# A change to a kernel

A Trainium2 kernel in raw Bass. Each change is traced through the code before it is run; then its result is given, and at the end why.

## The inputs

From the reference program:

~~~python
D_MODEL = 1024
BATCH = 1
SEQ = 512
DEPTH = 2
MEM_LEN = 256
ROPE_THETA = 10000.0
EPS = 1e-6
Q_BLOCK = 128
MAX_POS_OFFSET = 4096
DIFF_HEADS = 8
DIFF_HEAD_DIM = 64
DIFF_V_DIM = 2 * DIFF_HEAD_DIM
DIFF_QK_W = DIFF_HEADS * 2 * DIFF_HEAD_DIM
DIFF_V_W = DIFF_HEADS * DIFF_V_DIM
MLA_HEADS = 8
MLA_Q_LORA = 384
MLA_KV_LORA = 256
MLA_NOPE_DIM = 64
MLA_ROPE_DIM = 32
MLA_V_DIM = 64
MLA_QK_DIM = MLA_NOPE_DIM + MLA_ROPE_DIM
MLA_V_W = MLA_HEADS * MLA_V_DIM
CROSS_HEADS = 4
CROSS_HEAD_DIM = 128
CROSS_W = CROSS_HEADS * CROSS_HEAD_DIM
N_BRANCHES = 3
D_FF = 4 * D_MODEL
IN_SIZES = (DIFF_QK_W, DIFF_QK_W, DIFF_V_W, MLA_Q_LORA, MLA_KV_LORA + MLA_ROPE_DIM, CROSS_W, N_BRANCHES * D_MODEL)
IN_WIDTH = sum(IN_SIZES)
D_MIX = D_MODEL
W_GROUP = D_MIX // 4
HEAD_DIM = 64
ROT_DIM = HEAD_DIM // 4
ROPE_THETA_2 = 500000.0
DSA_HEADS = W_GROUP // HEAD_DIM
IDX_HEADS = 8
IDX_DIM = 32
IDX_ROT = IDX_DIM // 4
DSA_TOPK = 256
NSA_HEADS = W_GROUP // HEAD_DIM
CMP_LEN = 32
def setup_inputs(seed=0):
    out = dict(first_inputs(seed))
    for name, value in second_inputs(seed + 1).items():
        if name != "x":
            out[name + "_2"] = value
    return out
def setup_inputs(seed=0):
    import zlib
    import numpy as np
    out = dict(_drawn_inputs(seed))
    spreads = {}
    factors = {'g_mix': 4.753,
     'b_gate': 8.0,
     'diff_q_gain': 8.0,
     'diff_k_gain': 7.863,
     'diff_lambda': 3.702,
     'diff_out_gain': 7.744,
     'mla_qa_gain': 8.0,
     'mla_kva_gain': 8.0,
     'mla_q_gain': 8.0,
     'mla_k_gain': 8.0,
     'mem_gain': 8.0,
     'cross_q_gain': 8.0,
     'cross_k_gain': 8.0,
     'g_mlp': 2.876,
     'pe_cmp_2': 64.0,
     'norm_w_2': 4.89,
     'w_cmp_k_2': 8.0,
     'w_cmp_v_2': 3.893,
     'pool_scale_2': 8.0}
    for name, (base, spread) in spreads.items():
        noise = np.random.default_rng([zlib.crc32(name.encode()), seed]).standard_normal(out[name].shape)
        drawn = base * np.exp(spread * noise) if base else spread * noise
        out[name] = __import__('jax').numpy.asarray(drawn.astype(out[name].dtype))
    for name, factor in factors.items():
        out[name] = (out[name] * factor).astype(out[name].dtype)
    return out
~~~

## The kernel

This version passes the check below. Parts that the changes do not touch are left out, as marked.

~~~python
from contextlib import ExitStack
import math
import numpy as np
import concourse.bass as bass
from concourse import mybir
F32 = mybir.dt.float32
BF16 = mybir.dt.bfloat16
F32R = mybir.dt.float32r
I32 = mybir.dt.int32
ALU = mybir.AluOpType
ACT = mybir.ActivationFunctionType
AX = mybir.AxisListType
P = 128
SEQ, D, DEPTH, MEM = 512, 1024, 2, 256
TT = SEQ // P
KC = D // P
W512 = 512
# ... lines 18 to 22 left out
QLORA, KVLORA = 384, 256
# ... lines 24 to 26 left out
LATW = QLORA + KVLORA + MROPE
HD2, IH, ID, TOPK = 64, 8, 32, 128
NCMP, CLEN, CSTR = 31, 32, 16
ROT, IROT = 16, 8
A_Q, A_K, A_V, A_QI, A_KI, A_WI = 0, 256, 320, 384, 640, 672
A_W = 680
Z_AGATE, Z_B, Z_BGATE, Z_C = 680, 936, 1588, 1844
B_Q, B_KC, B_VC, B_KS, B_VS, B_KW, B_VW, B_G = 0, 256, 320, 384, 448, 512, 576, 640
B_W = 652
SLOTS = 4
PARTS = 2
# ... lines 38 to 43 stand in the diff
    def __init__(self, groups):
        self.groups = groups
        self.names = list(groups)
        hosts = [n for n in self.names if "inside" not in groups[n] and "beside" not in groups[n]]
        self.half = {n: k % 2 for k, n in enumerate(hosts)}
# ... lines 49 to 52 left out
    def emptied(self, name):
        upto = self.names[:self.index(name) + 1]
        return (sum(self.groups[n]["by"] == "act" for n in upto),
                sum(self.groups[n]["by"] == "dve" for n in upto))
def program(nc, io, out):
    ctx = ExitStack()
    with ctx:
# ... lines 60 to 69 left out
            "ht": [sb(f"h_feature_major_{n}", [P, KC, SEQ], F32R) for n in ("high", "low")],
            "ring": sb("weight_ring", [P, SLOTS, W512]),
            "parts": sb("weight_parts", [P, PARTS, 2, W512], F32R),
# ... lines 73 to 89 left out
        for name, where, at, chunks, width in (("memt", "outs_at", 4096, KC, MEM), ("ot", "arena_at", 0, 16, SEQ),
                                               ("ut", "arena_at", 0, 16, SEQ), ("latt", "outs_at", 0, 5, SEQ),
                                               ("mrg", "outs_at", 0, KC, SEQ)):
# ... lines 93 to 95 left out
        m["ps"] = ctx.enter_context(nc.psum_tensor("ps", [P, 8, W512], F32))
# ... lines 97 to 134 left out
        self.nc, self.io, self.m = nc, io, m
# ... lines 136 to 171 left out
            v.scalar_tensor_tensor(view(m["arena"], t * D, D), rows, 1.0, rows, ALU.mult, ALU.mult,
                                   accum_out=m["x_squares"][:, 0, t:t + 1])
# ... lines 174 to 200 left out
        for k, shift in ((0, 0.25), (1, 0.0)):
# ... lines 202 to 233 left out
    "mem_normed", "cross_normed", "latent_normed", "diff_roped", "mla_roped", "mla_scales",
    "outs_ready", "merging_done", "merged_high", "merged", "left_turned", "left_split",
# ... lines 236 to 242 stand in the diff
    def __init__(self, layer):
        self.layer, self.program = layer, {}
# ... lines 245 to 254 left out
class Layer:
    def __init__(self, nc, m, s, groups, layer, prev):
        self.nc, self.m, self.s, self.groups, self.layer, self.prev = nc, m, s, groups, layer, prev
        self.order = Order(groups)
        self.slabs = slabs_of(groups)
        self.slab_at = {key: n for n, key in enumerate(self.slabs)}
        self.last = [None, None]
        self.highs = 0
        self.high_by_act = ()
        self.first_wait = {}
    def banks(self, name):
        k = self.order.half[name]
        return self.m["ps"][:, 4 * k + (2 if "beside" in self.groups[name] else 0):4 * k + 4, :]
    def last_before(self, n, of):
        return max(k for k in range(len(self.prev.slabs)) if k % of == n % of)
    def load_slabs(self, sp, between=None):
        for n, (name, k) in enumerate(self.slabs):
# ... lines 272 to 274 left out
            if n >= SLOTS:
                sp.wait_ge(self.s["slab_split"], n - SLOTS + 1)
# ... lines 277 to 283 stand in the diff
    def parts_of(self, n):
        g = self.groups[self.slabs[n][0]]
        width = g["cols"][1] * per_slab(g)
        return (self.m["ring"][:, n % SLOTS, 0:width],) + tuple(self.m["parts"][:, n % PARTS, j, 0:width] for j in range(2))
    def wait_slab(self, eng, n):
        eng.wait_ge(self.s["slab_landed"][n % SLOTS], 16 * (n // SLOTS + 1))
        if n >= PARTS:
            self.wait_used(eng, n - PARTS)
        elif self.prev:
            self.prev.wait_used(eng, self.last_before(n, PARTS))
    def wait_used(self, eng, n):
        name, k = self.slabs[n]
        last_of = lambda x: self.groups[x]["chunks"] - per_slab(self.groups[x])
        if k == last_of(name):
            eng.wait_ge(self.s["banks_full"], self.order.index(name) + 1)
        else:
            eng.wait_ge(self.s["parts_free"], sum(c < last_of(x) for x, c in self.slabs[:n + 1]))
    def split_slabs(self, pool, between=None):
        for n, (name, k) in enumerate(self.slabs):
            if between and (name, k) in between:
                between[name, k]()
            raw, high, low = self.parts_of(n)
            if n not in self.high_by_act:
                self.wait_slab(pool, n)
                self.nc.gpsimd.tensor_tensor(high, raw, self.m["zero"][:].broadcast_to([P, raw.shape[1]]),
                                             ALU.add).then_inc(self.s["slab_high"], 1)
            pool.wait_ge(self.s["slab_high"], n + 1)
            self.nc.gpsimd.tensor_tensor(low, raw, high.bitcast(F32), ALU.subtract).then_inc(self.s["slab_split"], 1)
    def write_slab_highs(self, act, numbers):
        for n in numbers:
            raw, high, _ = self.parts_of(n)
            self.wait_slab(act, n)
            act.wait_ge(self.s["slab_high"], n)
            self.nc.scalar.activation(high, raw, ACT.Copy).then_inc(self.s["slab_high"], 1)
    def emptied(self, eng, name):
        a, d = self.order.emptied(name)
        if a and not self.groups[name].get("alone"):
            eng.wait_ge(self.s["act_emptied"], a)
        if d:
            eng.wait_ge(self.s["dve_emptied"], d)
    def begin(self, pe, name):
        half = self.order.half[name]
        if "beside" not in self.groups[name]:
            if self.last[half]:
                self.emptied(pe, self.last[half])
            elif self.prev:
                self.prev.emptied(pe, self.prev.last[half])
# ... lines 331 to 337 stand in the diff
            def scores():
                self.emptied(pe, first)
                A.scores(lo)
                A.scores(lo + 1)
            self.project(pe, *before_turns, {4: scores})
        else:
            self.emptied(pe, first)
        parts = [(0, A.scores), (3, A.turn), (4, A.weight)]
        for i in range(lo, hi + 1):
            if i == lo + 3:
                self.emptied(pe, max(self.last, key=self.order.index))
            A.round(i, lo, hi, parts, ahead)
# ... lines 350 to 356 stand in the diff
    def project(self, pe, name, act, before=None):
        self.begin(pe, name)
        g, banks, parts = self.groups[name], self.banks(name), self.m["parts"]
        width, chunks, at = g["cols"][1], g["chunks"], g.get("at", 0)
        per = per_slab(g)
        for k in range(0, chunks, per):
            n = self.slab_at[name, k]
            if before and k in before:
                before[k]()
            tiles = g.get("tiles", TT) if g["major"] == "token" else width // P
            if "by_tile" in g and k + per == chunks:
                self.last_slab_by_tile(pe, g, n, k, banks, act).then_inc(self.s["banks_full"], 1)
                break
            for i, (a, b) in enumerate(((0, 0), (1, 0), (0, 1))):
# ... lines 371 to 377 stand in the diff
                        if g["major"] == "token":
                            last = self.nc.tensor.matmul(banks[:, t, 0:width], h[:, cut], w, **ends)
                        else:
                            last = self.nc.tensor.matmul(banks[:, t, :], w[:, cut], h, **ends)
            last.then_inc(self.s["banks_full" if k + per == chunks else "parts_free"], 1)
    def last_slab_by_tile(self, pe, g, n, k, banks, act):
# ... lines 384 to 390 stand in the diff
        return last
    def turn(self, pe, name, tiles, per_bank=W512):
        self.begin(pe, name)
        banks = self.banks(name)
        for bank, col, src in tiles:
            width = src.shape[1]
            dst = banks[0:width, bank, col:col + P]
# ... lines 398 to 401 left out
        last.then_inc(self.s["banks_full"], 1)
    def turn_rows(self, pe, names, rows, normed):
        for name in names:
            self.begin(pe, name)
        for t, (signal, count) in enumerate(normed):
            pe.wait_ge(self.s[signal], count)
# ... lines 408 to 426 left out
            v.tensor_tensor(x[:, :, 0:W512], self.banks(name), x[:, :, 0:W512], ALU.add).then_inc(self.s["dve_emptied"], 1)
# ... lines 428 to 479 left out
    def full(self, eng, name):
        eng.wait_ge(self.s["banks_full"], self.order.index(name) + 1)
    def write_high(self, name, pieces):
        self.full(self.nc.scalar, name)
        for high, low, src, gain in pieces:
            self.nc.scalar.activation(high, src, ACT.Copy, scale=gain).then_inc(self.s["high_written"], 1)
    def write_low(self, name, pieces, per_bank=1):
        for i, (high, low, src, gain) in enumerate(pieces):
# ... lines 488 to 495 left out
    def round(self, i, lo, hi, parts, ahead=0):
# ... lines 497 to 508 left out
        pe, a, last = self.nc.tensor, self.units[u], None
# ... lines 510 to 521 left out
        src = self.m["ps"][:, 2 * (u % 2):2 * (u % 2) + 2, 0:32 * a["tiles"]].rearrange("p j (t n) -> p j t n", n=32)[:, :, :, 0:a["width"]]
        out = a["stats"][:, 0]
        v.tensor_reduce(out, src, AX.X, ALU.max, negate=True)
# ... lines 525 to 531 left out
        r, p_ = a["stats"][:, 1], self.by_tile(u)
# ... lines 533 to 538 left out
        v.tensor_tensor(r, r, a["gate"], ALU.mult)
# ... lines 540 to 542 left out
        pe, a, last = self.nc.tensor, self.units[u], None
# ... lines 544 to 546 left out
        p_ = self.by_tile(u)
# ... lines 548 to 552 left out
        pe, a, last = self.nc.tensor, self.units[u], None
# ... lines 554 to 610 left out
        blocks, rows = max(1, a["n"] // P), min(P, a["n"])
# ... lines 612 to 661 left out
                last = v.tensor_scalar(p_, p_, r[:, j:j + 1], a["gate"][:, j:j + 1], ALU.mult, ALU.mult)
# ... lines 663 to 672 left out
        last = dve.tensor_reduce(out, self.m["ps"][:, 2 * (u % 2):2 * (u % 2) + 2, 0:a["n"]],
                                 AX.X, ALU.max, negate=True)
# ... lines 675 to 694 left out
        rows, width = min(P, a["n"]), max(P, a["n"])
        if "tiles" in a:
            rows, width = a["width"], P * a["tiles"]
# ... lines 698 to 703 left out
def view(buf, at, *shape):
    size = int(np.prod(shape))
    names = "abcd"[:len(shape)]
    flat = buf[:, at:at + size]
    if len(shape) == 1:
        return flat
    return flat.rearrange(f"p ({' '.join(names)}) -> p {' '.join(names)}",
                          **{n: x for n, x in zip(names[1:], shape[1:])})
class Columns:
    def __init__(self, buf):
        self.buf, self.at = buf, 0
# ... lines 715 to 719 left out
def bc(ap, shape, *axes):
    for a in axes:
        ap = ap.unsqueeze(a)
    return ap.broadcast_to(list(shape))
def block_one(nc, io, m, s, layer, prev):
    tok = lambda w, c0, width, chunks=KC, by="act", **kw: dict(w=w, cols=(c0, width), chunks=chunks, major="token", by=by, **kw)
    feat = lambda w, c0, chunks=KC, by="act", **kw: dict(w=w, cols=(c0, W512), chunks=chunks, major="feature", by=by, **kw)
    turned, parts = dict(by="act"), dict(by="dve")
    w_in = io["w_in"]
# ... lines 729 to 751 left out
        half, b = int(name[-2]) if name[0] != "o" else 0, int(name[-1])
# ... lines 753 to 758 left out
    for half in range(2):
# ... lines 760 to 767 left out
        for half in range(2):
            groups[f"down{f}{half}"] = tok(io["w_mlp2"], half * W512, W512, FF // P // 2, by="dve", row0=f * FF // 2,
                                         **(dict(by_tile=True) if f and half else {}))
    L = Layer(nc, m, s, groups, layer, prev)
    full = L.full
# ... lines 773 to 775 left out
    L.high_by_act = set(highs_mem) | {L.slab_at[name, 0] + k for name in led for k in range(KC)}
    start = m["opening"]
    x, ht, arena, outs, ps, ident = m["x"], m["ht"], m["arena"], m["outs"], m["ps"], m["ident"]
# ... lines 779 to 795 left out
    gated, merging = (m[n][:, 0:2].rearrange("p a b n -> p (a b) n") for n in ("probs", "probs_t"))
# ... lines 797 to 821 left out
    FINISHED = U2 + MH // 2
# ... lines 823 to 841 left out
    A = Attention(nc, m, s, units)
    assert U3 == len(units)
    one = lambda name: io[name][layer:layer + 1]
# ... lines 845 to 864 left out
    def four(name, dst, at, gains, width=SEQ):
# ... lines 866 to 880 left out
    if True:
# ... lines 882 to 1016 left out
            def empty(name, dst, tiles=4, width=W512):
                full(act, name)
                a.activation(dst, L.banks(name)[:, 0:tiles, 0:width], ACT.Copy).then_inc(emptied, 1)
# ... lines 1020 to 1201 left out
        def _(dve):
# ... lines 1203 to 1411 left out
                    v.tensor_tensor(ot[1][:, chunk, :], ps[:, units[u]["bank"], :], ot[0][:, chunk, :].bitcast(F32),
                                    ALU.subtract).then_inc(s["finished"], 1)
# ... lines 1414 to 1428 left out
                    v.tensor_tensor(merging if b == 0 else gated, L.banks(name), g, ALU.mult).then_inc(s["dve_emptied"], 1)
# ... lines 1430 to 1453 left out
            for f in range(2):
                for j in range(ups):
                    L.highs += 1
                    dve.wait_ge(s["high_written"], L.highs)
                    v.tensor_tensor(ut[1][:, 4 * j:4 * j + 4, :], rect[(f * ups + j) % 2], ut[0][:, 4 * j:4 * j + 4, :].bitcast(F32),
                                    ALU.subtract).then_inc(s["dve_emptied"], 1)
# ... lines 1460 to 1475 left out
def block_two(nc, io, m, s, layer, prev):
    w_in, x, ht, arena, outs, ps, ident = io["w_in_2"], m["x"], m["ht"], m["arena"], m["outs"], m["ps"], m["ident"]
# ... lines 1478 to 1502 stand in the diff
    kst, kwt = ar.take(SEQ), ar.take(SEQ)
    kcv_at = ar.at
    kcv = ar.take(SEQ)
    blocks = ar.take(CLEN, NCMP)
# ... lines 1507 to 1513 stand in the diff
    dup = ar.take(4, TT, P)
    fm = view(outs, 0, 16, SEQ)
    hn = view(outs, 0, TT, D)
    junk = view(arena, 0, TT, D)
    mixed = ht
    wcmp = m["probs_t"][:].rearrange("p a b (j e) -> p (a b j) e", e=HD2)
    tmp = m["probs"][:].rearrange("p a b n -> p (a b n)")
    c = Columns(m["small"])
    norm_w, conv_w, pool_s, pe_t = c.take(KC), c.take(3, 2), c.take(2), c.take(CLEN)
    rope2 = c.take(TT, 24)
    rope_cmp = c.take(ROT)
    pool_w, inv_count = c.take(2, P), c.take(2, SEQ)
    tile_stats = c.take(2, 2, 2, TT)
    st_h, sg, top8 = c.take(TT), c.take(TT, 12), c.take(8)
    units = []
    rows = (slice(0, 64), slice(64, 128))
    for p2 in range(2):
        gates = sg[:, :, 6 * p2:6 * p2 + 6].rearrange("p i (j k) -> p k j i", j=2)
        shared = dict(pair=p2, bank=6 + p2, room=0, chunk=2 + p2)
        units.append(dict(shared, kind=0, i=0, n=TT * NCMP, tiles=TT, width=NCMP, mask=(m["cmp16"], 0), last=False,
                          q=[qbt[r, p2, :] for r in rows], k=[kcmpt[r, :] for r in rows], v=[vcmp[0:NCMP, 0:HD2]] * 2,
                          gate=gates[:, 0], stats=tile_stats[:, p2]))
# ... lines 1536 to 1552 left out
    A = Attention(nc, m, s, units)
    U = len(units)
    index = [(i, quad) for i in range(1, TT) for quad in range(2)]
    one = lambda name: io[name][layer:layer + 1]
# ... lines 1557 to 1566 left out
    n_small = 16 * len(small)
# ... lines 1568 to 1573 left out
    if True:
        @block.sync
        def _(sp):
            def load_gain():
                L.emptied(sp, "b_t0")
                sp.dma_start(gain, io["final_norm_w_2"].partition_broadcast(P)).then_inc(s["gain_landed"], 16)
            L.load_slabs(sp, {("wo0", 0): load_gain} if final else {})
            if final:
                for t in range(TT):
                    sp.wait_ge(s["left_out"], t + 1)
                    sp.wait_ge(s["right_out"], t + 1)
                    sp.dma_start(io["out"][0, t * P:(t + 1) * P, :], y[:, t, :]).then_inc(s["stored"], 16)
                sp.wait_ge(s["stored"], 16 * TT)
# ... lines 1587 to 1644 stand in the diff
                for r in range(4):
                    last = t_.matmul(L.banks(name)[:, r, 0:(i + 1) * P], qit[32 * r:32 * r + 32, quad, i * P:(i + 1) * P],
                                     kit[32 * r:32 * r + 32, 0:(i + 1) * P], start=True, stop=True)
                last.then_inc(s["banks_full"], 1)
            def turn_a(k):
                pe.wait_ge(s["a_ready"], 1)
                if k == 0:
                    L.turn(pe, "a_t0", [(b, t * P, src) for t in range(TT) for b, src in enumerate(
                        (za[:, t, 0:P], za[:, t, P:2 * P], dup[:, 0, t, :], dup[:, 1, t, :]))])
# ... lines 1654 to 1660 stand in the diff
                else:
                    L.turn(pe, "b_t1", [(0, t * P, zb[:, t, B_KC:B_KC + P]) for t in range(TT)])
            def turn_cmp():
                pe.wait_ge(s["cmp_ready"], 1)
                L.begin(pe, "cmp_t")
                t_.matmul(L.banks("cmp_t")[:, 0, 0:NCMP], kcmp[0:NCMP].rearrange("p a e -> p (a e)"), ident[0:NCMP, 0:NCMP],
                          start=True, stop=True).then_inc(s["banks_full"], 1)
# ... lines 1668 to 1694 stand in the diff
            a = nc.scalar
            done = s["act_emptied"]
            def load_small(which):
                with nc.allow_non_contiguous_dma("vectors of a layer, four bytes each"):
                    for dst, src in which:
                        act.dma_start(dst, src).then_inc(s["small_loaded"], 16)
            load_small(small[:1])
            def empty(name, pieces):
                full(act, name)
                for dst, src, func, scale in pieces:
                    last = a.activation(dst, src, func, scale=scale)
                last.then_inc(done, 1)
            def relu_of(w):
                i, quad = index[w]
                n, name = (i + 1) * P, f"ix{i}{quad}"
                full(act, name)
                if i >= 2:
                    act.wait_ge(s["index_added"], i - 1)
                a.activation(relu[:, quad, :, 0:n], L.banks(name)[:, :, 0:n], ACT.Relu, scale=ID ** -0.5).then_inc(done, 1)
                a.drain()
                for r in range(4):
                    h = A_WI + 4 * quad + r
                    last = a.activation(relu[:, quad, r, 0:n], relu[:, quad, r, 0:n], ACT.Copy, scale=za[:, i, h:h + 1])
                last.then_inc(s["index_relu"], 1)
# ... lines 1719 to 1721 left out
            act.wait_ge(s["small_loaded"], 16)
            for k in range(2):
                L.write_high(f"h_t{k}", split[k])
            act.wait_ge(s["w_small"], 1)
# ... lines 1726 to 1756 stand in the diff
            L.write_slab_highs(act, highs_out)
# ... lines 1758 to 1760 left out
            def left_out(t):
                act.wait_ge(s["row_ready"], t + 1)
                a.activation(y[:, t, 0:W512], x_gained[:, t, :], ACT.Copy, scale=st_h[:, t:t + 1]).then_inc(s["left_out"], 1)
# ... lines 1764 to 1775 left out
        def _(dve):
# ... lines 1777 to 1788 left out
            def rotate_heads(buf, at, heads, width, half, table):
                hv = buf[:, :, at:at + heads * width].rearrange("p t (h d) -> p t h d", h=heads)
                shape = (TT, heads, half)
                cs = [bc(rope2[:, :, table + k * half:table + (k + 1) * half], (P,) + shape, 2) for k in range(2)]
                rotate(hv[:, :, :, 0:half], hv[:, :, :, half:2 * half], cs[0], cs[1], shape)
            L.row_scales(dve, st_h)
            L.norm_even(dve, st_h, 1, x, hn)
            v.memset(pool_w, 0.0).then_inc(s["w_small"], 1)
            dve.wait_ge(s["small_loaded"], 16)
            for k in range(2):
                L.write_low(f"h_t{k}", split[k])
            dve.wait_ge(s["small_loaded"], n_small)
# ... lines 1801 to 1804 left out
            for t in range(TT):
# ... lines 1806 to 1819 stand in the diff
                by_key = relu.rearrange("p a r n -> p n (a r)")
                v.tensor_reduce(work[:, 0:n - P], by_key[:, 0:n - P, :], AX.X, ALU.add)
                v.tensor_reduce(score[:, n - P:n], by_key[:, n - P:n, :], AX.X, ALU.add).then_inc(s["index_added"], 1)
                v.drain()
                v.tensor_tensor(work[:, n - P:n], score[:, n - P:n], m["causal"][:], ALU.add)
                v.drain()
                def take():
                    v.max(top8, work[:, 0:n])
                    v.drain()
                    v.match_replace(work[:, 0:n], top8, work[:, 0:n], MARK)
                    v.drain()
                def close_choice():
                    take()
                    v.tensor_scalar(chosen[:, i, 0:n], work[:, 0:n], MARK, NEG, ALU.not_equal, ALU.mult).then_inc(s["chosen"], 1)
                rounds = [take] * (TOPK // 8 - 1) + [close_choice]
                for r in rounds[:len(rounds) - later]:
# ... lines 1836 to 1852 stand in the diff
                if unit["closing"]:
                    dve.wait_ge(s["weighted"], n + 1)
                    chunk, new = unit["chunk"], fresh[unit["pair"]]
                    v.tensor_tensor(new, ps[:, unit["bank"], :], fm[:, chunk, :], ALU.mult)
                    v.drain()
                    v.tensor_copy(mixed[0][:, chunk, :], new)
                    v.drain()
# ... lines 1860 to 1877 stand in the diff
                return
# ... lines 1879 to 1896 left out
                v.tensor_tensor(cols, L.banks("wo1")[:, t, :], cols, ALU.add).then_inc(s["x_added"], 1)
# ... lines 1898 to 1901 left out
def constants():
# ... lines 1903 to 1921 left out
    inv_count = np.stack([np.repeat(per_channel[2 * k:2 * k + 2], 64, axis=0) for k in range(2)], axis=1)
# ... lines 1923 to 1934 left out
    arrays, io = {}, {}
# ... lines 1936 to 1938 left out
        io[name] = nc.dram_tensor(f"in_{name}", a.shape, mybir.dt.from_np(a.dtype), kind="ExternalInput").ap()
# ... lines 1940 to 1943 left out
~~~

## The check

Each version is built for the chip and then run in the instruction-level simulator with its race detector on. The run must end, and the outputs must be finite and agree with the reference within bounds. A version can fail by a data race, a semaphore race, a deadlock, NaN or inf, wrong values, a read of memory that it has not written, or a refusal by the build. The simulator fills memory that was never written with NaN and refuses most reads of bytes that still belong to an earlier tile. The race detector takes semaphore waits and drains, with what follows from them, as order. Queue order serves between TensorE's matmuls and transposes, except in the row-tile case below; on another engine it does not order a compute instruction's write after an earlier compute instruction's read, whatever the distance. It also counts as data races, when nothing orders them, two engines on one PSUM bank and 32-partition quadrant, reads included; two matmuls from different row tiles of one tiling mode into one bank and quadrant; and two Pool instructions in which different Q7 cores both read or both write the same 16 partitions, the cores being counted from each operand's start partition. A wait on an engine's compute instruction covers its earlier compute instructions. Most reads of SBUF or PSUM bytes last written under another tensor's name are refused, padding included.

## Change 1, to the kernel above

~~~diff
--- before.py
+++ after.py
@@ -38,6 +38,8 @@
 LATER = 4
 def per_slab(g):
     return 2 if g["cols"][1] == W512 // 2 and g["chunks"] % 2 == 0 else 1
+def chunk_of(g, k):
+    return g["order"][k] if "order" in g else k
 def slabs_of(groups):
     return [(name, k) for name, g in groups.items() if g.get("w") is not None for k in range(0, g["chunks"], per_slab(g))]
 class Order:
@@ -236,7 +238,7 @@
 )
 TWO_SEMS = (
     "index_relu", "index_added", "a_ready", "b_ready", "blocks_ready", "cmp_ready", "chosen", "pooled",
-    "w_small", "pool_mixed", "gated",
+    "w_small", "pool_high", "mixers_done", "gated",
     "gain_landed", "left_gained", "rooted", "row_ready", "left_out", "right_out", "stored",
 )
 class Programs:
@@ -277,7 +279,7 @@
             elif self.prev:
                 sp.wait_ge(self.prev.s["slab_split"], self.last_before(n, SLOTS) + 1)
             c0, width = g["cols"]
-            r0, per = g.get("row0", 0) + k * P, per_slab(g)
+            r0, per = g.get("row0", 0) + chunk_of(g, k) * P, per_slab(g)
             src = g["w"][self.layer:self.layer + 1, r0:r0 + per * P, c0:c0 + width]
             sp.dma_start(self.m["ring"][:, n % SLOTS, 0:per * width].rearrange("p (k n) -> p k n", k=per),
                          src.rearrange("a (k p) n -> p (a k) n", p=P)).then_inc(self.s["slab_landed"][n % SLOTS], 16)
@@ -331,7 +333,7 @@
         self.last[half] = name
         if half in self.first_wait:
             pe.wait_ge(*self.first_wait.pop(half))
-    def attend(self, pe, A, lo, hi, before_turns=None, projection=None, finished=None, every=1):
+    def attend(self, pe, A, lo, hi, before_turns=None, projection=None, finished=None, every=1, made={}):
         ahead, first = 0, self.last[0]
         if before_turns:
             ahead = 2
@@ -350,7 +352,7 @@
         self.first_wait = {0: (self.s["exped"], hi), 1: (self.s["finished"], finished or hi)}
         tail = [lambda i=i: A.round(i, lo, hi, parts) for i in (hi + 1, hi + 2, hi + 3)]
         if projection:
-            self.project(pe, *projection, {1 + every * k: f for k, f in enumerate(tail)})
+            self.project(pe, *projection, made | {1 + every * k: f for k, f in enumerate(tail)})
         else:
             for f in tail:
                 f()
@@ -371,7 +373,7 @@
                 if i != 1:
                     pe.wait_ge(self.s["slab_split" if b else "slab_high"], n + 1)
                 for j in range(per):
-                    w, h = parts[:, n % PARTS, b, j * width:(j + 1) * width], act[a][:, at + k + j, :]
+                    w, h = parts[:, n % PARTS, b, j * width:(j + 1) * width], act[a][:, at + chunk_of(g, k + j), :]
                     ends = dict(start=k + j == 0 and i == 0, stop=k + j == chunks - 1 and i == 2)
                     for t in range(tiles):
                         cut = slice(t * P, (t + 1) * P)
@@ -384,7 +386,7 @@
         pe.wait_ge(self.s["slab_split"], n + 1)
         for t in range(TT):
             for i, (a, b) in enumerate(((0, 0), (1, 0), (0, 1))):
-                w, h = self.m["parts"][:, n % PARTS, b, 0:W512], act[a][:, g.get("at", 0) + k, t * P:(t + 1) * P]
+                w, h = self.m["parts"][:, n % PARTS, b, 0:W512], act[a][:, g.get("at", 0) + chunk_of(g, k), t * P:(t + 1) * P]
                 last = self.nc.tensor.matmul(banks[:, t, 0:W512], h, w, start=False, stop=i == 2)
             if t < TT - 1:
                 last.then_inc(self.s["tile_full"], 1)
@@ -1478,25 +1480,26 @@
     tok = lambda w, c0, width, by="act": dict(w=w, cols=(c0, width), chunks=KC, major="token", by=by)
     feat = lambda c0, width=W512: dict(w=w_in, cols=(c0, width), chunks=KC, major="feature", by="act")
     turned, by_dve = dict(by="act"), dict(by="dve")
-    wo = lambda half: tok(io["w_out_2"], half * W512, W512, "dve")
+    wo = lambda half: dict(tok(io["w_out_2"], half * W512, W512, "dve"), order=(4, 5, 6, 7, 2, 3, 0, 1))
     groups = {
         "h_t0": by_dve, "h_t1": by_dve,
         "za0": tok(w_in, 0, A_W // 2), "za1": tok(w_in, A_W // 2, A_W // 2),
-        "zb0": tok(w_in, Z_B, B_W // 2),
-        "a_t0": dict(turned, inside="zb1"), "a_t1": dict(turned, inside="zb1"), "zb1": tok(w_in, Z_B + B_W // 2, B_W // 2),
-        "ix10": dict(turned, inside="ag"), "ix11": dict(turned, inside="ag"), "ag": feat(Z_AGATE, 256),
-        "b_t0": dict(turned, inside="f0"), "b_t1": dict(turned, inside="f0"),
+        "a_t0": dict(turned, inside="f2"), "a_t1": dict(turned, inside="f2"), "f2": feat(Z_C + 2 * W512),
+        "ix10": dict(turned, inside="f0"), "ix11": dict(turned, inside="f0"),
         "ix20": dict(turned, inside="f0"), "ix21": dict(turned, inside="f0"), "f0": feat(Z_C),
-        "ix30": dict(turned, inside="bg"), "ix31": dict(turned, inside="bg"), "bg": feat(Z_BGATE, 256), "cmp": turned,
-        "f1": feat(Z_C + W512),
-        "cmp_t": dict(turned, inside="f2"), "f2": feat(Z_C + 2 * W512),
-        "pool": by_dve, "wo0": wo(0), "wo1": dict(wo(1), by_tile=True),
+        "ix30": dict(turned, inside="f1"), "ix31": dict(turned, inside="f1"), "f1": feat(Z_C + W512),
+        "zb0": tok(w_in, Z_B, B_KS),
+        "b_t1": dict(turned, inside="zb1"), "cmp": dict(turned, inside="zb1"), "zb1": tok(w_in, Z_B + B_KS, B_W - B_KS),
+        "pool": dict(by_dve, inside="ag"), "b_t0": dict(turned, inside="ag"), "ag": feat(Z_AGATE, 256),
+        "cmp_t": dict(turned, inside="bg"), "bg": dict(feat(Z_BGATE, 256), beside="ag"),
+        "wo0": wo(0), "wo1": dict(wo(1), by_tile=True),
     }
     L = Layer(nc, m, s, groups, layer, prev)
     full = L.full
     wo0 = L.slab_at["wo0", 0]
-    highs_out = range(wo0 + PARTS, wo0 + 2 * KC)
-    L.high_by_act = set(highs_out)
+    highs_out = range(wo0 + 4, wo0 + 2 * KC)
+    zb0 = L.slab_at["zb0", 0]
+    L.high_by_act = set(range(zb0, wo0)) | set(highs_out)
     ar = Columns(arena)
     za, zb = ar.take(TT, A_W), ar.take(TT, B_W)
     qat, kat, qit, kit, qbt = ar.take(2, SEQ), ar.take(SEQ), ar.take(2, SEQ), ar.take(SEQ), ar.take(2, SEQ)
@@ -1507,7 +1510,7 @@
     kcmp, vcmp, kcmpt = ar.take(2, HD2), ar.take(2 * HD2), ar.take(NCMP)
     relu_at = ar.at
     relu = ar.take(2, 4, SEQ)
-    pads = [view(arena, at, 2, 16 + SEQ) for at in (relu_at + 2048, relu_at + 2048 + 1056, kcv_at)]
+    means = view(arena, kcv_at, 2, SEQ)
     fresh = [view(arena, relu_at + SEQ * k, SEQ) for k in range(2)]
     score, work = ar.take(SEQ), ar.take(SEQ)
     chosen = ar.take(TT * 256).bitcast(BF16).rearrange("p (t n) -> p t n", t=TT)
@@ -1587,58 +1590,88 @@
         @block.gpsimd
         def _(pool):
             g = nc.gpsimd
-            def causal_mixers():
-                L.emptied(pool, "f2")
-                pool.wait_ge(s["index_added"], TT - 1)
-                u, s1, s2 = pads
-                sh = lambda b, k: b[:, :, 16 - k:16 + SEQ - k]
-                y, gate, d_u = fm[:, 8:10, :], fm[:, 10:12, :], fm[:, 12:14, :]
-                for p_ in pads:
-                    g.memset(p_[:, :, 0:16], 0.0)
-                for k in range(2):
-                    g.tensor_tensor(u[:, k, 16:], fm[:, 6 + k, :], fm[:, 8 + k, :], ALU.mult)
-                    g.tensor_tensor(gate[:, k, :], gate[:, k, :], fm[:, 4 + k, :], ALU.mult)
+            sum_a, sum_b, d_u = fm[:, 0:2, :], fm[:, 2:4, :], fm[:, 12:14, :]
+            tap, y, u, gate = fm[:, 4:6, :], fm[:, 6:8, :], fm[:, 8:10, :], fm[:, 10:12, :]
+            low, high = rows
+            def window(dst, src, shift, r, k):
+                g.tensor_copy(dst[r, k, 0:shift], src[r, k, 0:shift])
+                g.tensor_tensor(dst[r, k, shift:], src[r, k, shift:], src[r, k, 0:SEQ - shift], ALU.add)
+            def window_2(k):
+                if k == 0:
+                    L.emptied(pool, "f2")
+                    pool.wait_ge(s["small_loaded"], n_small)
+                window(sum_a, d_u, 1, slice(0, P), k)
+            def window_4(k):
+                g.drain()
+                window(sum_b, sum_a, 2, slice(0, P), k)
+            def window_8():
+                g.drain()
+                window(sum_a, sum_b, 4, slice(0, P), 1)
+            def window_16():
+                g.drain()
+                window(sum_b, sum_a, 8, high, 1)
+                g.drain()
+            def mean(r, k):
+                g.drain()
+                g.tensor_tensor(means[r, k], (sum_a if r is low else sum_b)[r, k], inv_count[r, k], ALU.mult)
+                g.drain()
+            def subtract(k):
+                g.drain()
+                g.tensor_tensor(d_u[:, k, :], means[:, k, :], d_u[:, k, :], ALU.subtract)
+                if k == 1:
+                    g.drain().then_inc(s["pooled"], 1)
+            def product(k):
+                if k == 0:
+                    L.emptied(pool, "f1")
+                g.tensor_tensor(u[:, k, :], y[:, k, :], u[:, k, :], ALU.mult)
+            def gate_product(k):
+                g.tensor_tensor(gate[:, k, :], gate[:, k, :], tap[:, k, :], ALU.mult)
+            def last_tap(k):
+                g.drain()
+                g.tensor_scalar(y[:, k, :], u[:, k, :], conv_w[:, 2, k:k + 1], None, ALU.mult)
+            def take_tap(j, k):
+                g.drain()
+                g.tensor_scalar(tap[:, k, 2 - j:], u[:, k, 0:SEQ - 2 + j], conv_w[:, j, k:k + 1], None, ALU.mult)
+            def add_tap(j, k):
+                g.drain()
+                g.tensor_tensor(y[:, k, 2 - j:], y[:, k, 2 - j:], tap[:, k, 2 - j:], ALU.add)
+            def finish_mixers():
+                add_tap(0, 0)
+                add_tap(0, 1)
                 g.drain()
                 for k in range(2):
-                    g.tensor_scalar(y[:, k, :], sh(u, 2)[:, k, :], conv_w[:, 0, k:k + 1], None, ALU.mult)
-                for j in (1, 2):
-                    for k in range(2):
-                        g.tensor_scalar(s1[:, k, 16:], sh(u, 2 - j)[:, k, :], conv_w[:, j, k:k + 1], None, ALU.mult)
-                    g.drain()
-                    for k in range(2):
-                        g.tensor_tensor(y[:, k, :], y[:, k, :], s1[:, k, 16:], ALU.add)
-                    g.drain()
-                g.tensor_copy(s1[:, :, 16:17], d_u[:, :, 0:1])
-                for k in range(2):
                     g.tensor_tensor(y[:, k, :], y[:, k, :], gate[:, k, :], ALU.mult)
-                    g.tensor_tensor(s1[:, k, 17:], d_u[:, k, 1:], d_u[:, k, 0:SEQ - 1], ALU.add)
                 g.drain()
+                full(pool, "bg")
                 for k in range(2):
                     g.tensor_copy(mixed[0][:, 4 + k, :], y[:, k, :])
-                    g.tensor_tensor(sh(s2, 0)[:, k, :], sh(s1, 0)[:, k, :], sh(s1, 2)[:, k, :], ALU.add)
                 g.drain()
                 for k in range(2):
                     g.tensor_tensor(mixed[1][:, 4 + k, :], y[:, k, :], mixed[0][:, 4 + k, :].bitcast(F32), ALU.subtract)
-                g.tensor_tensor(sh(s1, 0)[:, 1, :], sh(s2, 0)[:, 1, :], sh(s2, 4)[:, 1, :], ALU.add)
-                g.drain()
-                g.tensor_tensor(sh(s2, 0)[64:P, 1, :], sh(s1, 0)[64:P, 1, :], sh(s1, 8)[64:P, 1, :], ALU.add)
-                g.drain()
-                means = sh(u, 0)
-                for r, src in zip(rows, (s1, s2)):
-                    for k in range(2):
-                        g.tensor_tensor(means[r, k], sh(src, 0)[r, k], inv_count[r, k], ALU.mult)
-                g.drain()
+                pool.wait_ge(s["pool_high"], 1)
                 for k in range(2):
-                    g.tensor_tensor(d_u[:, k, :], means[:, k, :], d_u[:, k, :], ALU.subtract)
-                g.drain().then_inc(s["pooled"], 1)
-            L.split_slabs(pool, {("wo0", PARTS): causal_mixers})
+                    g.tensor_tensor(mixed[1][:, 6 + k, :], fm[:, 14 + k, :], mixed[0][:, 6 + k, :].bitcast(F32), ALU.subtract)
+                g.drain().then_inc(s["mixers_done"], 1)
+            L.split_slabs(pool, {
+                ("f0", 3): lambda: window_2(0), ("f0", 6): lambda: window_2(1),
+                ("f1", 1): lambda: window_4(0), ("f1", 4): lambda: window_4(1), ("f1", 7): window_8,
+                ("zb0", 0): window_16, ("zb0", 1): lambda: mean(low, 0), ("zb0", 2): lambda: mean(low, 1),
+                ("zb0", 3): lambda: mean(high, 0), ("zb0", 4): lambda: mean(high, 1),
+                ("zb0", 5): lambda: subtract(0), ("zb0", 6): lambda: subtract(1),
+                ("zb1", 0): lambda: product(0), ("zb1", 2): lambda: product(1),
+                ("zb1", 4): lambda: gate_product(0), ("zb1", 6): lambda: gate_product(1),
+                ("ag", 0): lambda: last_tap(0), ("ag", 2): lambda: last_tap(1),
+                ("ag", 4): lambda: take_tap(1, 0), ("ag", 6): lambda: take_tap(1, 1),
+                ("bg", 0): lambda: add_tap(1, 0), ("bg", 2): lambda: add_tap(1, 1),
+                ("bg", 4): lambda: take_tap(0, 0), ("bg", 6): lambda: take_tap(0, 1),
+                ("wo0", 2): finish_mixers,
+            })
         @block.tensor
         def _(pe):
             t_ = nc.tensor
             L.turn_rows(pe, ("h_t0", "h_t1"), hn, (("h_normed", 1), ("h_normed_act", 1), ("h_normed", 2), ("h_normed_act", 2)))
             L.project(pe, "za0", ht, {4 * k: lambda k=k: L.emptied(pe, f"h_t{k}") for k in range(2)})
-            for name in ("za1", "zb0"):
-                L.project(pe, name, ht)
+            L.project(pe, "za1", ht)
             def index_scores(i, quad):
                 name = f"ix{i}{quad}"
                 L.begin(pe, name)
@@ -1654,7 +1687,10 @@
                 else:
                     L.turn(pe, "a_t1", [(b, t * P, za[:, t, A_QI + b * P:A_QI + (b + 1) * P]) for t in range(TT) for b in range(2)])
             def turn_b(k):
-                pe.wait_ge(s["b_ready"], 1)
+                if k:
+                    L.emptied(pe, "zb0")
+                else:
+                    pe.wait_ge(s["b_ready"], 1)
                 if k == 0:
                     L.turn(pe, "b_t0", [(b, t * P, src) for t in range(TT) for b, src in enumerate(
                         (zb[:, t, 0:P], zb[:, t, P:2 * P], dup[:, 2, t, :], dup[:, 3, t, :]))])
@@ -1668,27 +1704,31 @@
             def first_index():
                 L.emptied(pe, "a_t1")
                 index_scores(1, 0)
-            L.project(pe, "zb1", ht, {3: lambda: turn_a(0), 6: lambda: turn_a(1)})
-            L.project(pe, "ag", ht, {2: first_index, 4: lambda: index_scores(1, 1)})
-            L.project(pe, "f0", ht, {1: lambda: turn_b(0), 3: lambda: turn_b(1), 5: lambda: index_scores(2, 0), 7: lambda: index_scores(2, 1)})
-            L.project(pe, "bg", ht, {2: lambda: index_scores(3, 0), 6: lambda: index_scores(3, 1)})
-            pe.wait_ge(s["blocks_ready"], 1)
-            pe.wait_ge(s["small_loaded"], n_small)
-            L.begin(pe, "cmp")
-            for j in range(CLEN):
-                for b, r in enumerate(rows):
-                    last = t_.matmul(L.banks("cmp")[0:NCMP, b, 0:HD2], blocks[r, j, :], wcmp[r, j, :],
-                                     start=j == 0, stop=j == CLEN - 1)
-            last.then_inc(s["banks_full"], 1)
-            L.project(pe, "f1", ht)
-            L.project(pe, "f2", ht, {4: turn_cmp})
-            L.attend(pe, A, 0, U, finished=4)
-            pe.wait_ge(s["pooled"], 1)
-            L.begin(pe, "pool")
-            for k in range(2):
-                last = t_.matmul(L.banks("pool")[:, k, :], pool_w[:, k, :], fm[:, 12 + k, :], start=True, stop=True)
-            last.then_inc(s["banks_full"], 1)
-            L.project(pe, "wo0", mixed, {0: lambda: pe.wait_ge(s["finished"], 4), 6: lambda: pe.wait_ge(s["pool_mixed"], 1)})
+            def compress():
+                pe.wait_ge(s["blocks_ready"], 1)
+                pe.wait_ge(s["small_loaded"], n_small)
+                L.begin(pe, "cmp")
+                for j in range(CLEN):
+                    for b, r in enumerate(rows):
+                        last = t_.matmul(L.banks("cmp")[0:NCMP, b, 0:HD2], blocks[r, j, :], wcmp[r, j, :],
+                                         start=j == 0, stop=j == CLEN - 1)
+                last.then_inc(s["banks_full"], 1)
+            def mix_pools():
+                pe.wait_ge(s["pooled"], 1)
+                L.begin(pe, "pool")
+                for k in range(2):
+                    last = t_.matmul(L.banks("pool")[:, k, :], pool_w[:, k, :], fm[:, 12 + k, :], start=True, stop=True)
+                last.then_inc(s["banks_full"], 1)
+            L.project(pe, "f2", ht, {5: lambda: turn_a(0), 7: lambda: turn_a(1)})
+            L.project(pe, "f0", ht, {1: first_index, 3: lambda: index_scores(1, 1), 5: lambda: index_scores(2, 0), 7: lambda: index_scores(2, 1)})
+            L.project(pe, "f1", ht, {3: lambda: index_scores(3, 0), 5: lambda: index_scores(3, 1)})
+            L.project(pe, "zb0", ht)
+            L.project(pe, "zb1", ht, {1: lambda: turn_b(1), 6: compress})
+            L.project(pe, "ag", ht, {2: mix_pools, 6: lambda: turn_b(0)})
+            L.project(pe, "bg", ht, {4: turn_cmp})
+            L.attend(pe, A, 0, U, projection=("wo0", mixed), finished=4,
+                     made={0: lambda: pe.wait_ge(s["mixers_done"], 1), 4: lambda: pe.wait_ge(s["finished"], 2),
+                           6: lambda: pe.wait_ge(s["finished"], 3), 7: lambda: pe.wait_ge(s["finished"], 4)})
             L.project(pe, "wo1", mixed)
         @block.scalar
         def _(act):
@@ -1726,31 +1766,44 @@
             load_small(small[1:])
             def empty_tokens(name, dst, at, width):
                 empty(name, [(dst[:, :, at:at + width], L.banks(name)[:, :, 0:width], ACT.Copy, 1.0)])
+            def highs(name, first, count):
+                at = L.slab_at[name, 0]
+                L.write_slab_highs(act, range(at + first, at + first + count))
             empty_tokens("za0", za, 0, A_W // 2)
             empty_tokens("za1", za, A_W // 2, A_W // 2)
-            empty_tokens("zb0", zb, 0, B_W // 2)
             bank = L.banks("a_t0")
             empty("a_t0", [(qat, bank[:, 0:2, :], ACT.Copy, HD2 ** -0.5), (kat, bank[:, 2, :], ACT.Copy, 1.0), (kit, bank[:, 3, :], ACT.Copy, 1.0)])
             empty("a_t1", [(qit, L.banks("a_t1")[:, 0:2, :], ACT.Copy, 1.0)])
-            empty_tokens("zb1", zb, B_W // 2, B_W // 2)
-            relu_of(0)
-            relu_of(1)
-            a.activation(sg, zb[:, :, B_G:B_G + 12], ACT.Sigmoid).then_inc(s["gated"], 1)
-            empty("ag", [(fm[:, 0:2, :], L.banks("ag")[:, 0:2, :], ACT.Silu, 1.0)])
-            bank = L.banks("b_t0")
-            empty("b_t0", [(qbt, bank[:, 0:2, :], ACT.Copy, HD2 ** -0.5), (kst, bank[:, 2, :], ACT.Copy, 1.0), (kwt, bank[:, 3, :], ACT.Copy, 1.0)])
-            empty("b_t1", [(kcv, L.banks("b_t1")[:, 0, :], ACT.Copy, 1.0)])
-            relu_of(2)
-            relu_of(3)
+            empty("f2", [(fm[:, 12:14, :], L.banks("f2")[:, 0:2, :], ACT.Copy, 1.0), (fm[:, 14:16, :], L.banks("f2")[:, 2:4, :], ACT.Silu, 1.0)])
+            for w in range(4):
+                relu_of(w)
             empty("f0", [(fm[:, 4:8, :], L.banks("f0"), ACT.Copy, 1.0)])
             relu_of(4)
             relu_of(5)
-            empty("bg", [(fm[:, 2:4, :], L.banks("bg")[:, 0:2, :], ACT.Silu, 1.0)])
+            highs("zb0", 0, 2)
+            empty("f1", [(fm[:, 8:10, :], L.banks("f1")[:, 0:2, :], ACT.Copy, 1.0), (fm[:, 10:12, :], L.banks("f1")[:, 2:4, :], ACT.Silu, 1.0)])
+            highs("zb0", 2, 6)
+            highs("zb1", 0, 2)
+            empty_tokens("zb0", zb, 0, B_KS)
+            highs("zb1", 2, 2)
+            empty("b_t1", [(kcv, L.banks("b_t1")[:, 0, :], ACT.Copy, 1.0)])
+            highs("zb1", 4, 4)
             bank = L.banks("cmp")
             empty("cmp", [(kcmp[0:NCMP, 0, :], bank[0:NCMP, 0, 0:HD2], ACT.Copy, 1.0), (vcmp[0:NCMP, 0:HD2], bank[0:NCMP, 1, 0:HD2], ACT.Copy, 1.0), (vcmp[0:NCMP, HD2:], bank[0:NCMP, 1, 0:HD2], ACT.Copy, 1.0)])
-            empty("f1", [(fm[:, 8:10, :], L.banks("f1")[:, 0:2, :], ACT.Copy, 1.0), (fm[:, 10:12, :], L.banks("f1")[:, 2:4, :], ACT.Silu, 1.0)])
+            highs("ag", 0, 2)
+            empty_tokens("zb1", zb, B_KS, B_W - B_KS)
+            highs("ag", 2, 2)
+            a.activation(sg, zb[:, :, B_G:B_G + 12], ACT.Sigmoid).then_inc(s["gated"], 1)
+            highs("bg", 0, 1)
+            bank = L.banks("b_t0")
+            empty("b_t0", [(qbt, bank[:, 0:2, :], ACT.Copy, HD2 ** -0.5), (kst, bank[:, 2, :], ACT.Copy, 1.0), (kwt, bank[:, 3, :], ACT.Copy, 1.0)])
+            highs("bg", 1, 1)
+            empty("ag", [(fm[:, 0:2, :], L.banks("ag")[:, 0:2, :], ACT.Silu, 1.0)])
+            highs("bg", 2, 2)
             empty("cmp_t", [(kcmpt, L.banks("cmp_t")[:, 0, 0:NCMP], ACT.Copy, 1.0)])
-            empty("f2", [(fm[:, 12:14, :], L.banks("f2")[:, 0:2, :], ACT.Copy, 1.0), (fm[:, 14:16, :], L.banks("f2")[:, 2:4, :], ACT.Silu, 1.0)])
+            empty("bg", [(fm[:, 2:4, :], L.banks("bg")[:, 0:2, :], ACT.Silu, 1.0)])
+            L.emptied(act, "pool")
+            a.activation(mixed[0][:, 6:8, :], fm[:, 14:16, :], ACT.Copy).then_inc(s["pool_high"], 1)
             a.activation(m["warm"][:], m["zero"][:], ACT.Exp)
             A.steps(0, U, (3, A.copy), (0, A.exp))
             a.activation(m["warm"][:], m["zero"][:], ACT.Sqrt)
@@ -1806,14 +1859,6 @@
                 v.tensor_copy(dup[:, 0, t, :].rearrange("p (j d) -> p j d", j=2), bc(za[:, t, A_K:A_K + HD2], [P, 2, HD2], 1))
                 v.tensor_copy(dup[:, 1, t, :].rearrange("p (j d) -> p j d", j=4), bc(za[:, t, A_KI:A_KI + ID], [P, 4, ID], 1))
             v.drain().then_inc(s["a_ready"], 1)
-            L.emptied(dve, "zb1")
-            rotate_heads(zb, B_Q, 4, HD2, ROT // 2, 0)
-            rotate_heads(zb, B_KS, 1, HD2, ROT // 2, 0)
-            rotate_heads(zb, B_KW, 1, HD2, ROT // 2, 0)
-            for t in range(TT):
-                for d, at in ((2, B_KS), (3, B_KW)):
-                    v.tensor_copy(dup[:, d, t, :].rearrange("p (j d) -> p j d", j=2), bc(zb[:, t, at:at + HD2], [P, 2, HD2], 1))
-            v.drain().then_inc(s["b_ready"], 1)
             def choose(i, later=0):
                 n = (i + 1) * P
                 dve.wait_ge(s["index_relu"], 2 * i)
@@ -1836,17 +1881,37 @@
                     r()
                 return rounds[len(rounds) - later:]
             choose(1)
+            v.drain()
+            choose(2)
+            v.drain()
+            rest = choose(3, 10)
             L.emptied(dve, "b_t1")
             for j in range(0, CLEN, CSTR):
                 src = kcv[:, j:j + NCMP * CSTR].rearrange("p (n j) -> p j n", j=CSTR)
                 v.tensor_tensor(blocks[:, j:j + CSTR, :], src, bc(pe_t[:, j:j + CSTR], [P, CSTR, NCMP], 2), ALU.add)
             v.drain().then_inc(s["blocks_ready"], 1)
-            choose(2)
+            rotate_heads(zb, B_Q, 4, HD2, ROT // 2, 0)
+            for r in rest[:2]:
+                r()
             L.emptied(dve, "cmp")
             rotate(kcmp[0:NCMP, 0, 0:8], kcmp[0:NCMP, 0, 8:16], rope_cmp[0:NCMP, 0:8], rope_cmp[0:NCMP, 8:16], (8,))
             v.tensor_copy(kcmp[0:NCMP, 1, :], kcmp[0:NCMP, 0, :]).then_inc(s["cmp_ready"], 1)
-            last_rounds = choose(3, LATER)
-            L.emptied(dve, "f1")
+            L.emptied(dve, "zb1")
+            rotate_heads(zb, B_KS, 1, HD2, ROT // 2, 0)
+            rotate_heads(zb, B_KW, 1, HD2, ROT // 2, 0)
+            for t in range(TT):
+                for d, at in ((2, B_KS), (3, B_KW)):
+                    v.tensor_copy(dup[:, d, t, :].rearrange("p (j d) -> p j d", j=2), bc(zb[:, t, at:at + HD2], [P, 2, HD2], 1))
+            v.drain().then_inc(s["b_ready"], 1)
+            full(dve, "pool")
+            for k in range(2):
+                last = v.scalar_tensor_tensor(fm[:, 14 + k, :], L.banks("pool")[:, k, :], pool_s[:, k:k + 1], fm[:, 14 + k, :],
+                                              ALU.mult, ALU.mult)
+            last.then_inc(s["dve_emptied"], 1)
+            for r in rest[2:len(rest) - LATER]:
+                r()
+            last_rounds = rest[len(rest) - LATER:]
+            L.emptied(dve, "bg")
             dve.wait_ge(s["gated"], 1)
             def close(n):
                 unit = units[n]
@@ -1860,18 +1925,6 @@
                     v.tensor_tensor(mixed[1][:, chunk, :], new, mixed[0][:, chunk, :].bitcast(F32),
                                     ALU.subtract).then_inc(s["finished"], 1)
             A.steps(0, U, (0, A.maximum), (1, A.scale), (4, close), between={2 + 2 * k: r for k, r in enumerate(last_rounds)})
-            def mix_in(src, at, chunks):
-                v.drain()
-                v.tensor_copy(mixed[0][:, at:at + chunks, :], src)
-                v.drain()
-                return v.tensor_tensor(mixed[1][:, at:at + chunks, :], src, mixed[0][:, at:at + chunks, :].bitcast(F32), ALU.subtract)
-            L.emptied(dve, "f2")
-            full(dve, "pool")
-            for k in range(2):
-                last = v.scalar_tensor_tensor(fm[:, 14 + k, :], L.banks("pool")[:, k, :], pool_s[:, k:k + 1], fm[:, 14 + k, :],
-                                              ALU.mult, ALU.mult)
-            last.then_inc(s["dve_emptied"], 1)
-            mix_in(fm[:, 14:16, :], 6, 2).then_inc(s["pool_mixed"], 1)
             L.add_left(dve, "wo0", junk)
             if not final:
                 L.add_right(dve, "wo1", 1)
~~~

### Trace

1. The hunks, in order.
- `chunk_of` is added. It steers the DMA rows in `load_slabs`, the activation chunk in `project`, and `last_slab_by_tile`.
- `pool_mixed` gives way to `pool_high` and `mixers_done`.
- `attend` takes `made` and merges it with the tail rounds.
- The groups are reordered: `zb0`/`zb1` split at `B_KS`=384, `pool` sits inside `ag`, `bg` beside `ag`, `cmp_t` inside `bg`, and `wo` has an order.
- `high_by_act` now also covers `zb0` to `bg`.
- The padded buffers go; `means` sits at `kcv_at`.
- The Pool mixers are cut into pieces between slabs, in `fm` chunks 0–13.
- The TensorE, ScalarE and VectorE sequences are reordered to suit.

2. Does PE order match the `groups` index that `full` and `emptied` count by? PE gives za0, za1, a_t0, a_t1, f2, ix10, ix11, ix20, ix21, f0, ix30, ix31, f1, zb0, b_t1, cmp, zb1, pool, b_t0, ag, cmp_t, bg, wo0, wo1, which is the dict's order. ScalarE empties in that order without `pool`, `wo0` and `wo1`, and VectorE does h_t0, h_t1, pool, wo0, wo1. Counts agree.

3. Do the callback keys exist? Widths 512, 384 and 268 give `per_slab` 1, keys 0..7. `ag` and `bg`, width 256, give keys 0, 2, 4, 6. `("bg",6)`, `{2: mix_pools, 6: ...}` and `{4: turn_cmp}` all exist. In `wo0` the tail takes keys 1, 2, 3 and `made` takes 0, 4, 6, 7, with no collision.

4. Slab highs by ScalarE: zb0 2+6, zb1 2+2+4, ag 2+2, bg 1+1+2. All 24 appear, in order. `slab_high` is shared with Pool: ScalarE waits for n, and Pool waits for n+1 before each low, so Pool's next increment at wo0 follows ScalarE's last. The increments are ordered.

5. Deadlock on ScalarE? zb0 slab 1 waits for f1's last slab, and PE's f1 needs only f0 and ix emptyings made earlier. zb1 slabs 0, 1 need zb0 slabs 6, 7. zb1 slab 3 needs PE past key 1, where `turn_b(1)` waits on `zb0` emptied, which precedes `highs("zb1", 2, 2)`. zb1 slabs 4..7 need slabs 2..5 used, before `compress` at key 6. ag slab 3 needs key 2, where `mix_pools` begins in half 0 and waits for `zb1` emptied; that emptying precedes `highs("ag", 2, 2)`. bg slab 0 needs ag key 4, before `turn_b(0)`. bg slab 1 needs ag complete, after `b_t0`; bg slab 3 needs bg key 2, before `turn_cmp`. No cycle.

6. VectorE and Pool waits. `blocks_ready` needs `b_t1` emptied; then `cmp`, `zb1`, `b_ready` and `full(dve, "pool")` follow PE's order. `turn_b(0)` begins after `pool`, needing dve_emptied 3, which VectorE gives after `b_ready` without needing b_t0. `index_added` 1 and 2 come from choose(1), choose(2) before relu 2 and 4. Pool's `emptied(pool, "f2")` at f0 key 3 and `"f1"` at zb1 key 0 are met by earlier ScalarE work.

7. wo0. `finish_mixers` precedes slab 2, so slabs 0 and 1 are ready while PE waits on `mixers_done`. It needs `bg` full and `pool_high`, both independent of wo0. ScalarE writes highs from wo0+4 only after `A.steps`; the last turn and weighting run at keys 2 and 3, before key 4. That explains the 4. No hang.

8. Is the window arithmetic right? sum_a[0], sum_a[1] get window 2; sum_b[0], sum_b[1] window 4; sum_a[1] then 8; sum_b[high,1] then 16. `mean` takes low from sum_a (2, 8) and high from sum_b (4, 16), matching the old code. Heads `0:shift` are copied, so nothing unwritten is read.

9. Half-partition Pool instructions: for `high`, cores are counted from partition 64, so core 0 touches partitions that core 4 serves in a full instruction. `window_16` drains before and after, and `mean` drains on both sides. Closed.

10. Convolution: `product` makes u=fm6·fm8; `last_tap` overwrites y after a drain. `take_tap(1,·)` writes tap from column 1, `add_tap` adds the same columns, then j=0 uses columns from 2. `gate_product` reads tap before a drain separates it from `take_tap`. Values match the padded form.

11. Could `means` collide? It covers 1024 words: kcv (512) and the first 512 of `blocks`. Pool finishes with it in `subtract(1)`, before zb0 slab 6's low. ScalarE writes kcv after `b_t1`, which PE issues after all of zb0's `slab_split` waits. VectorE writes blocks after that. Ordered.

12. sum_a and sum_b share fm 0:4 with the SiLU gates. ScalarE writes them after `ag` and `bg` are full, and PE waited for `pooled` inside `ag`. fm 12:14 is read by PE after `pooled` too.

13. A moved ScalarE read: `sg` from zb follows `empty_tokens("zb1", ...)`, whose old separation held relu's `a.drain()`. By the Trainium skill's semaphore rule for the engines, same-engine queue order is not completion. `highs("ag", 2, 2)` waits on slab ag 1 used, which PE reaches only after its `begin(pe, "pool")` waited for `zb1` emptied. Completion therefore returns to ScalarE before the read.

14. VectorE: `v.drain()` is put between the choices, so `work` is not rewritten under its last read. choose(3,10) runs 6 of 16 rounds; `rest` is split 2, 4, 4. Code in between leaves `work` and `top8` alone. Rotating B_Q touches columns 0..255 while PE turns 256..383.

15. PSUM. `ag` uses 2 tiles, banks 4 and 5; `bg` has banks 6 and 7, so ScalarE emptying one while PE writes the other is on different banks, which the Trainium skill's PSUM page allows. Half 1's earlier users were emptied when `ag` began. wo0 is the eleventh host, half 0, held by `first_wait` on `exped`; wo1 gets half 1, held on `finished` 4. Scores live in banks 0–3.

16. `mixed` is `ht`. Pool writes after `full(pool, "bg")`, ScalarE after emptying bg, VectorE after `emptied(dve, "bg")`. PE's last ht read is bg. Wo order (4,5,6,7,2,3,0,1) is applied alike to weight rows and activation chunks.

17. Hidden points: how `half` is filled for `cmp_t` inside a group that is itself `beside`, the unit order behind `finished` 2, 3, 4, and where `gain` sits. Kind 0 units have chunk 2+p2 and come first, which agrees with chunks 2 and 3 being awaited first. The rest is in lines left out.

18. Weighing: no printed line yields a fault. The riskiest access is `means` over kcv and blocks, closed by PE's zb0 `slab_split` waits before `b_t1`; next is the `sg` read, closed through `begin(pe, "pool")`. The forecast is a pass, with the unseen half assignment as the main reserve.

Verdict before the run: it passes the check (chance of passing: 77 in 100).

### Result

The version passed the check. It also gave the right result on a Trainium2 chip.

## Why change 1 passed

A near version failed with a data race:

~~~text
RaceCondition: Serialization hazard (Pool instruction with Q7 core 0 reading SBUF partitions 64-79 then Pool instruction with Q7 core 4 reading SBUF partitions 64-79): the earlier instruction is Pool instruction #1328 and engine Pool is only synchronized with Pool instructions through #1326 when the current instruction issues; two Q7 cores both reading, or both writing, the same 16 SBUF partitions at the same time can corrupt data and hang the Pool engine (seen on trn2 hardware). Make the Pool engine wait for the earlier instruction's completion before it issues the current one.
Earlier instruction:
[cut]
~~~

From that version to this one:

~~~diff
--- before.py
+++ after.py
@@ -1611,7 +1611,9 @@
                 g.drain()
                 window(sum_b, sum_a, 8, high, 1)
+                g.drain()
             def mean(r, k):
                 g.drain()
                 g.tensor_tensor(means[r, k], (sum_a if r is low else sum_b)[r, k], inv_count[r, k], ALU.mult)
+                g.drain()
             def subtract(k):
                 g.drain()
~~~

The easiest place to break is the half-partition Pool work, now run between weight slabs. `window(sum_b, sum_a, 8, high, 1)` and `mean(high, k)` use operands that start at partition 64, so core 0 reads partitions 64–79. The next Pool instruction is `g.tensor_tensor`'s counterpart in `split_slabs`, `self.nc.gpsimd.tensor_tensor(low, raw, high.bitcast(F32), ALU.subtract)`. It spans all 128 partitions from 0, so there core 4 reads 64–79. Between the two stands only `pool.wait_ge(self.s["slab_high"], n + 1)`, and ScalarE makes those increments for `zb0` without waiting for the half-partition instruction, so the wait does not show that it has completed.

The closing `g.drain()` in `window_16` and in `mean` keeps them apart. The near version lacks exactly these two. Its message names core 0 then core 4 on 64–79, with Pool synchronized only through #1326 while the earlier instruction is #1328. The earlier one is likely `window_16`'s add, the first such place in order. `mean(high, k)` would give the same cores.

The opening drains guard the other direction, full width before half. The rule on two cores comes from the message and the check. The Trainium skill's GPSIMD page agrees that consecutive Pool instructions are no barrier between cores.

The trace in hindsight. The forecast was right, and step 9 decided it: it counted cores from partition 64 and named the drains "before and after" in `window_16` and "on both sides" in `mean`. Step 18 nevertheless ranked `means` and `sg` as riskiest, ahead of the place where the near version failed.

Step 14 is false in "while PE turns 256..383": `L.emptied(dve, "b_t1")` stands before that rotation, so the turn is already finished. Its 6 of 16 rounds, then 2, 4 and 4, recount correctly.

Steps 5 and 15 rest on left-out lines for the half of `inside` groups, and step 7 on the left-out body of `round`. The pass settles step 17's doubts for the simulator; the chip run gave the right result too.

To carry over. To carry this further: when Pool instructions on operands starting at partition 64 are placed between full-width Pool instructions, check for a drain, or a Pool wait that proves completion, on both sides of each run of them, since a wait met by another engine that has not waited for those instructions, directly or through other engines, does not order Pool's cores.
